# A change to a kernel

A Trainium2 kernel in raw Bass for eight cores. Each change is traced through the code before it is run; then its result is given, and at the end why.

## The reference

~~~python
import jax, jax.numpy as jnp
from jax import lax
import numpy as np
D_MODEL = 1024
BATCH = 16
SEQ = 2048
DEPTH = 2
N_MIXERS = 2
N_HGRN_LAYERS = (DEPTH + N_MIXERS - 1) // N_MIXERS
N_CONV_LAYERS = DEPTH // N_MIXERS
MEM_LEN = 256
HGRN_HEADS = 8
HGRN_DIM = D_MODEL // HGRN_HEADS
HGRN_CHUNK = 64
CONV_WIDTH = 31
XATTN_HEADS = 4
XATTN_DIM = D_MODEL // XATTN_HEADS
D_FF = 2816
RMS_EPS = 1e-6
LN_EPS = 1e-5
kernel_name = "hgrn2_conformer_conv_interleaved_macaron_memxattn"
def rms_norm(x, g):
    xf = x.astype(jnp.float32)
    y = xf * lax.rsqrt(jnp.mean(xf * xf, axis=-1, keepdims=True) + RMS_EPS)
    return (y * g.astype(jnp.float32)).astype(x.dtype)
def layer_norm(x, g, b):
    xf = x.astype(jnp.float32)
    mu = jnp.mean(xf, axis=-1, keepdims=True)
    var = jnp.mean(jnp.square(xf - mu), axis=-1, keepdims=True)
    y = (xf - mu) * lax.rsqrt(var + LN_EPS)
    return (y * g.astype(jnp.float32) + b.astype(jnp.float32)).astype(x.dtype)
def swiglu_ffn(h, w_in, w_out):
    gate, up = jnp.split(h @ w_in, 2, axis=-1)
    return (jax.nn.silu(gate) * up) @ w_out
def hgrn2_mixer(h, w_in, head_norm, w_out, lb):
    B, S, D = h.shape
    n_chunks = S // HGRN_CHUNK
    f32 = jnp.float32
    q, f, i, g = jnp.split(h @ w_in, 4, axis=-1)
    q = jax.nn.silu(q.astype(f32))
    ff = f.astype(f32)
    lbf = lb.astype(f32)
    log_forget = jnp.log(lbf + (1.0 - lbf) * jax.nn.sigmoid(ff))
    k = (1.0 - lbf) * jax.nn.sigmoid(-ff)
    v = i.astype(f32)
    def to_chunks(t):
        return t.reshape(B, n_chunks, HGRN_CHUNK, HGRN_HEADS, HGRN_DIM).transpose(1, 0, 3, 2, 4)
    causal = jnp.tril(jnp.ones((HGRN_CHUNK, HGRN_CHUNK), dtype=bool))
    def chunk_step(state, inp):
        qb, kb, vb, gb = inp
        G = jnp.cumsum(gb, axis=2)
        o_inter = jnp.einsum('bhtk,bhkv->bhtv', qb * jnp.exp(G), state)
        diff = G[:, :, :, None, :] - G[:, :, None, :, :]
        decay = jnp.exp(jnp.where(causal[None, None, :, :, None], diff, -jnp.inf))
        scores = jnp.einsum('bhtk,bhsk,bhtsk->bhts', qb, kb, decay)
        o_intra = jnp.einsum('bhts,bhsv->bhtv', scores, vb)
        G_last = G[:, :, -1:, :]
        k_dec = kb * jnp.exp(G_last - G)
        new_state = state * jnp.exp(G_last[:, :, 0, :, None]) + jnp.einsum('bhsk,bhsv->bhkv', k_dec, vb)
        return new_state, o_inter + o_intra
    state0 = jnp.zeros((B, HGRN_HEADS, HGRN_DIM, HGRN_DIM), f32)
    _, o = lax.scan(chunk_step, state0, (to_chunks(q), to_chunks(k), to_chunks(v), to_chunks(log_forget)))
    o = o.transpose(1, 0, 3, 2, 4).reshape(B, S, HGRN_HEADS, HGRN_DIM).astype(h.dtype)
    o = rms_norm(o, head_norm.reshape(HGRN_HEADS, HGRN_DIM)).reshape(B, S, D)
    o = o * jax.nn.silu(g)
    return o @ w_out
def conformer_conv_mixer(h, w_in, b_in, dw, dw_b, ln_g, ln_b, w_out, b_out):
    D = h.shape[-1]
    a, gate = jnp.split(h @ w_in + b_in, 2, axis=-1)
    u = a * jax.nn.sigmoid(gate)
    u = lax.conv_general_dilated(
        u, dw.astype(u.dtype)[:, None, :], window_strides=(1,),
        padding=[(CONV_WIDTH - 1, 0)],
        dimension_numbers=('NWC', 'WIO', 'NWC'), feature_group_count=D) + dw_b
    u = jax.nn.silu(layer_norm(u, ln_g, ln_b))
    return u @ w_out + b_out
def memory_cross_attention(h, mem_n, wq, wkv, wo):
    B, S, D = h.shape
    q = (h @ wq).reshape(B, S, XATTN_HEADS, XATTN_DIM)
    k, v = jnp.split(mem_n @ wkv, 2, axis=-1)
    k = k.reshape(B, MEM_LEN, XATTN_HEADS, XATTN_DIM)
    v = v.reshape(B, MEM_LEN, XATTN_HEADS, XATTN_DIM)
    s = jnp.einsum('bshd,bmhd->bhsm', q, k).astype(jnp.float32) * (XATTN_DIM ** -0.5)
    p = jax.nn.softmax(s, axis=-1).astype(v.dtype)
    o = jnp.einsum('bhsm,bmhd->bshd', p, v).reshape(B, S, D)
    return o @ wo
def setup_inputs(seed: int = 0) -> dict:
    key = jax.random.key(seed)
    ks = iter(jax.random.split(key, 40))
    D, F, L = D_MODEL, D_FF, DEPTH
    nA, nB = N_HGRN_LAYERS, N_CONV_LAYERS
    def w(shape, fan_in):
        return jax.random.normal(next(ks), shape, jnp.float32) * (fan_in ** -0.5)
    def gain(shape):
        return 1.0 + 0.02 * jax.random.normal(next(ks), shape, jnp.float32)
    def bias(shape):
        return 0.02 * jax.random.normal(next(ks), shape, jnp.float32)
    return {
        "x": jax.random.normal(next(ks), (BATCH, SEQ, D), jnp.float32),
        "mem": jax.random.normal(next(ks), (BATCH, MEM_LEN, D), jnp.float32),
        "ffn1_norm": gain((L, D)),
        "ffn1_w_in": w((L, D, 2 * F), D),
        "ffn1_w_out": w((L, F, D), F),
        "mix_norm": gain((L, D)),
        "hgrn_w_in": w((nA, D, 4 * D), D),
        "hgrn_head_norm": gain((nA, D)),
        "hgrn_w_out": w((nA, D, D), D),
        "hgrn_lb_logits": 0.1 * jax.random.normal(next(ks), (nA + 1, D), jnp.float32),
        "conv_w_in": w((nB, D, 2 * D), D),
        "conv_b_in": bias((nB, 2 * D)),
        "conv_dw": w((nB, CONV_WIDTH, D), CONV_WIDTH),
        "conv_dw_b": bias((nB, D)),
        "conv_ln_g": gain((nB, D)),
        "conv_ln_b": bias((nB, D)),
        "conv_w_out": w((nB, D, D), D),
        "conv_b_out": bias((nB, D)),
        "xattn_norm": gain((L, D)),
        "xattn_wq": w((L, D, D), D),
        "xattn_wkv": w((L, D, 2 * D), D),
        "xattn_wo": w((L, D, D), D),
        "ffn2_norm": gain((L, D)),
        "ffn2_w_in": w((L, D, 2 * F), D),
        "ffn2_w_out": w((L, F, D), F),
        "mem_norm": gain((D,)),
        "final_norm": gain((D,)),
    }
def reference(x, mem, ffn1_norm, ffn1_w_in, ffn1_w_out, mix_norm,
              hgrn_w_in, hgrn_head_norm, hgrn_w_out, hgrn_lb_logits,
              conv_w_in, conv_b_in, conv_dw, conv_dw_b, conv_ln_g, conv_ln_b, conv_w_out, conv_b_out,
              xattn_norm, xattn_wq, xattn_wkv, xattn_wo,
              ffn2_norm, ffn2_w_in, ffn2_w_out, mem_norm, final_norm):
    mem_n = rms_norm(mem, mem_norm)
    lower_bounds = jnp.cumsum(jax.nn.softmax(hgrn_lb_logits.astype(jnp.float32), axis=0), axis=0)
    h = x
    for layer in range(DEPTH):
        h = h + 0.5 * swiglu_ffn(rms_norm(h, ffn1_norm[layer]), ffn1_w_in[layer], ffn1_w_out[layer])
        hn = rms_norm(h, mix_norm[layer])
        j = layer // N_MIXERS
        if layer % N_MIXERS == 0:
            mixed = hgrn2_mixer(hn, hgrn_w_in[j], hgrn_head_norm[j], hgrn_w_out[j], lower_bounds[j])
        else:
            mixed = conformer_conv_mixer(hn, conv_w_in[j], conv_b_in[j], conv_dw[j], conv_dw_b[j],
                                         conv_ln_g[j], conv_ln_b[j], conv_w_out[j], conv_b_out[j])
        h = h + mixed.astype(h.dtype)
        h = h + memory_cross_attention(rms_norm(h, xattn_norm[layer]), mem_n,
                                       xattn_wq[layer], xattn_wkv[layer], xattn_wo[layer])
        h = h + 0.5 * swiglu_ffn(rms_norm(h, ffn2_norm[layer]), ffn2_w_in[layer], ffn2_w_out[layer])
    return rms_norm(h, final_norm)
~~~

## The kernel

This version passes the check below. Parts that the changes do not touch are left out, as marked.

~~~python
import numpy as np
import concourse.bass as bass
import concourse.mybir as mybir
from concourse.bass_utils import run_bass_kernel_spmd
F32 = mybir.dt.float32
BF16 = mybir.dt.bfloat16
AF = mybir.ActivationFunctionType
ALU = mybir.AluOpType
D = 1024
KC = 8
FF = 2816
FC = 22
# ... lines 13 to 16 left out
RMS_EPS = 1e-6
# ... lines 18 to 38 left out
    def matmul(self, out, lhsT, rhs, start, stop):
        k = 4.0 if rhs.dtype == F32 else 1.0
        self._set(max(60.0, k * cols(rhs) * 0.4167 + 4), 230.0)
    def transpose(self, out, in_, identity):
        k = 4.0 if in_.dtype == F32 else 1.0
        self._set(max(60.0, k * in_.shape[0] * 0.4167 + 8), 230.0)
    def activation(self, out, in_, func, bias=0.0, scale=1.0, accum_out=None):
        p = sum(0.0 if type(a) in (int, float) else 93.0 for a in (bias, scale))
        q = 0.0 if accum_out is None else 190.0
        self._set(90 + p + q + 0.833 * cols(in_), 180.0, TABLES.get(func, 0))
    def _dve(self, n, rate, fixed=160.0):
        self._set(fixed + n * rate, 90.0)
    def tensor_tensor(self, out, in0, in1, op):
        self._dve(cols(out), 0.52 if narrow(out, in0, in1) else 1.04)
    def scalar_tensor_tensor(self, out, in0, scalar, in1, op0, op1):
        self._dve(cols(out), 1.04, 120.0 if cols(out) <= 128 else 160.0)
    def tensor_scalar(self, out, in0, scalar1, scalar2, op0, op1=None):
        two = 0.5 if onchip(out, in0) else 1.0
        self._dve(cols(out), 1.04 * two * (0.5 if narrow(out, in0) else 1.0))
    def tensor_copy(self, out, in_):
        two = 0.5 if onchip(out, in_) else 1.0
        self._dve(cols(out), 1.04 * two * (0.5 if narrow(out, in_) else 1.0))
    def reciprocal(self, out, in_):
        self._dve(cols(out), 6.25)
    def tensor_tensor_scan(self, out, data0, data1, initial, op0, op1):
        self._dve(cols(out), 2.12)
    def tensor_reduce(self, out, in_, op, axis):
        self._dve(cols(in_), 1.04)
    def memset(self, ap, value):
        self._dve(cols(ap), 0.52)
    def affine_select(self, out, in_, pattern, compare_op, fill, base, channel_multiplier):
        self._dve(cols(out), 1.04)
    def dma_start(self, out, in_, allow_slow_non_contiguous=False):
        n = out.shape[0] * cols(out)
        self._set(60.0, 2000.0 + n * 4 / 230.0)
# ... lines 74 to 106 left out
class Prog:
# ... lines 108 to 125 left out
    def op(self, eng, fn, reads=(), writes=(), dma=False):
        idx = len(self.ops)
        deps = set()
        for k in reads:
            w = self.last_w.get(k)
            if w is not None:
                deps.add(w)
        for k in writes:
            w = self.last_w.get(k)
            if w is not None:
                deps.add(w)
            deps.update(self.readers.get(k, ()))
        for k in reads:
            self.readers.setdefault(k, []).append(idx)
        for k in writes:
            self.last_w[k] = idx
            self.readers[k] = []
        deps.discard(idx)
        m = self.meter
        fn(m)
        busy, late = m.busy, m.late
        if dma and eng == "pool":
            busy = 900.0
        elif eng == "pool":
            busy *= 2.0
        self.ops.append(dict(eng=eng, fn=fn, deps=deps, dma=dma, signal=False, busy=busy, late=late, table=m.table))
        return idx
# ... lines 153 to 156 left out
        after = [[] for _ in range(n)]
# ... lines 158 to 160 left out
        at = [0.0] * n
# ... lines 162 to 217 left out
    def emit(self, sems, dma_sems):
# ... lines 219 to 228 left out
        half = len(dma_sems) // 2
        slot_rr = {"sp": 0, "pool": 0}
        for e in ENGS:
            for o in per_eng[e]:
                if o["dma"]:
# ... lines 234 to 237 left out
                    o["sem"] = ("dma", s)
# ... lines 239 to 243 left out
        def semobj(s):
            return dma_sems[s[1]] if s[0] == "dma" else sems[s[1]]
# ... lines 246 to 277 left out
class ABuf:
# ... lines 279 to 289 left out
    def keys(self, lo=0, hi=None):
        hi = self.n if hi is None else hi
        b0 = self.off + lo * self.esz
        b1 = self.off + hi * self.esz
        return [("pg", i) for i in range(b0 // PG, (b1 - 1) // PG + 1)]
# ... lines 295 to 302 left out
    def take(self, n, dtype):
        esz = 4 if dtype == F32 else 2
        nb = (n * esz + PG - 1) // PG * PG
        assert self.off + nb <= self.nbytes, ("arena overflow", self.off, nb, self.nbytes)
        b = ABuf(self.arena, self.off, n, dtype)
        self.off += nb
        return b
def build(T=2048, NSEQ=2, stages=None, dump=None):
    NT = T // 128
    NB = T // 512
    ALL = ["ffn1_0", "mix_0", "xattn_0", "ffn2_0", "ffn1_1", "mix_1", "xattn_1", "ffn2_1", "final"]
    stages = ALL if stages is None else stages
    nc = bass.Bass("TRN2", target_bir_lowering=False)
    def din(name, shape):
        return nc.dram_tensor(name, list(shape), F32, kind="ExternalInput").ap()
# ... lines 318 to 325 left out
    hg_wout_d = din("hgrn_w_out", [1, D, D])
# ... lines 327 to 334 left out
    cv_bout_d = din("conv_b_out", [1, D])
    xa_norm_d = din("xattn_norm", [2, D])
    xa_wq_d = din("xattn_wq", [2, D, D])
    xa_wkv_d = din("xattn_wkv", [2, D, 2 * D])
    xa_wo_d = din("xattn_wo", [2, D, D])
    mem_norm_d = din("mem_norm", [D])
    fin_norm_d = din("final_norm", [D])
# ... lines 342 to 348 stand in the diff
        def sb(name, shape, dt):
            return es.enter_context(nc.sbuf_tensor(name, list(shape), dt))
        h = sb("h", [128, NT, D], F32)
# ... lines 352 to 358 stand in the diff
        onesf = sb("onesf", [128, 128], F32)
        maskT = sb("maskT", [128, 128], BF16)
        rmask = sb("rmask", [128, 512], F32)
        stat = sb("stat", [128, 3, 32], F32)
# ... lines 363 to 371 stand in the diff
        block = es.enter_context(nc.Block())
        P = Prog()
        CV = Carver(arena, ARENA_B)
        CV.base = HNT_B
        hnT_buf = ABuf(arena, 0, KC * T, BF16)
        hnT = hnT_buf.ap.rearrange("p (c t) -> p c t", t=T)
        memt_buf = ABuf(arena, ARENA_B - 8192, 2 * D, F32)
# ... lines 379 to 385 stand in the diff
            return ps[:, b, :]
        def psb16(b):
            return ps[:, b, :].bitcast(BF16)
        for blk in range(NB):
            P.op("sp", lambda e, blk=blk: e.dma_start(out=h[:, blk * 4:(blk + 1) * 4, :], in_=x_d[0, blk * 512:(blk + 1) * 512, :].rearrange("(t p) d -> p t d", p=128)),
                 writes=[("h", blk * 4 + i) for i in range(4)], dma=True)
        P.op("pool", lambda e: e.memset(identf[:], 0.0), writes=["identf"])
        P.op("pool", lambda e: e.affine_select(out=identf[:], in_=identf[:], pattern=[[-1, 128]], compare_op=ALU.not_equal, fill=1.0, base=0, channel_multiplier=1), reads=["identf"], writes=["identf"])
        P.op("pool", lambda e: e.tensor_copy(out=ident[:], in_=identf[:]), reads=["identf"], writes=["ident"])
        P.op("pool", lambda e: e.memset(onesf[:], 1.0), writes=["onesf"])
        P.op("pool", lambda e: e.tensor_copy(out=ones[:], in_=onesf[:]), reads=["onesf"], writes=["ones"])
        P.op("pool", lambda e: e.affine_select(out=onesf[:], in_=onesf[:], pattern=[[1, 128]], compare_op=ALU.is_ge, fill=0.0, base=0, channel_multiplier=-1), reads=["onesf"], writes=["onesf"])
# ... lines 398 to 405 stand in the diff
        load_vec(V_L1, hg_lb_d[1])
        load_vec(V_HN, hg_hn_d[0])
        load_vec(V_BA, cv_bin_d[0, 0:D])
        load_vec(V_BG, cv_bin_d[0, D:2 * D])
        load_vec(V_DWB, cv_dwb_d[0])
        load_vec(V_LNG, cv_lng_d[0])
        load_vec(V_LNB, cv_lnb_d[0])
# ... lines 413 to 419 stand in the diff
            P.op("pe", lambda e, c=c: e.transpose(out=ps[:, b0, c * 32:c * 32 + CW], in_=dwtok[:, c * 128:(c + 1) * 128], identity=identf[0:CW, 0:CW]), reads=dwtok_buf.keys() + ["identf"], writes=psk(b0))
        P.op("dve", lambda e: e.tensor_copy(out=dwT[:], in_=ps[:, b0, 0:256].rearrange("p (c j) -> p c j", j=32)[:, :, 0:CW]), reads=psk(b0), writes=["dwT"])
        def load_gain(slot, src):
# ... lines 423 to 430 stand in the diff
        def begin_norm(gain_src):
            g = gslot[0] % 2
            gslot[0] += 1
            load_gain(g, gain_src)
            return g
        def block_rstd(blk):
# ... lines 437 to 439 left out
            P.op("act", lambda e: e.activation(out=stat[:, 1, c0:c0 + 4], in_=stat[:, 0, c0:c0 + 4], func=AF.Sqrt, bias=RMS_EPS, scale=1.0 / D), reads=[("ss", c) for c in range(c0, c0 + 4)], writes=[("sd", blk)])
            P.op("dve", lambda e: e.reciprocal(out=stat[:, 2, c0:c0 + 4], in_=stat[:, 1, c0:c0 + 4]), reads=[("sd", blk)], writes=[("rstd", blk)])
        def norm_block(blk, g, skip_rstd=False):
            if not skip_rstd:
                block_rstd(blk)
            for tt in range(blk * 4, blk * 4 + 4):
                s = tt % 2
                P.op("dve", lambda e, tt=tt, s=s: e.scalar_tensor_tensor(out=hn_tok[:, s, :], in0=h[:, tt, :], scalar=stat[:, 2, tt:tt + 1], in1=gB[:, g, :], op0=ALU.mult, op1=ALU.mult),
                     reads=[("h", tt), ("rstd", blk), ("gB", g)], writes=[("hn_tok", s)])
                b = P.bank()
                for c in range(KC):
                    P.op("pe", lambda e, c=c, s=s, b=b: e.transpose(out=psb16(b)[:, c * 128:(c + 1) * 128], in_=hn_tok[:, s, c * 128:(c + 1) * 128], identity=ident[:]),
                         reads=[("hn_tok", s), "ident"], writes=psk(b))
                eng = "act" if tt % 2 == 0 else "dve"
                if eng == "act":
                    fn = lambda e, tt=tt, b=b: e.activation(out=hnT[:, :, tt * 128:(tt + 1) * 128], in_=psb16(b).rearrange("p (c t) -> p c t", t=128), func=AF.Copy)
                else:
                    fn = lambda e, tt=tt, b=b: e.tensor_copy(out=hnT[:, :, tt * 128:(tt + 1) * 128], in_=psb16(b).rearrange("p (c t) -> p c t", t=128))
                P.op(eng, fn, reads=psk(b), writes=[k for c in range(KC) for k in hnT_buf.keys(c * T + tt * 128, c * T + (tt + 1) * 128)])
        fin_stage = [ABuf(arena, ARENA_B - 16384 + i * 4096, D, F32) for i in range(2)]
        fin_i = [0]
        def final_block(blk, g, sq_i):
            block_rstd(blk)
            for tt in range(blk * 4, blk * 4 + 4):
                fs = fin_stage[fin_i[0] % 2]
                fin_i[0] += 1
                P.op("dve", lambda e, tt=tt, fs=fs: e.scalar_tensor_tensor(out=fs.ap, in0=h[:, tt, :], scalar=stat[:, 2, tt:tt + 1], in1=gB[:, g, :], op0=ALU.mult, op1=ALU.mult),
                     reads=[("h", tt), ("rstd", blk), ("gB", g)], writes=fs.keys())
                P.op("sp", lambda e, tt=tt, fs=fs: e.dma_start(out=y_d[sq_i, tt * 128:(tt + 1) * 128, :], in_=fs.ap), reads=fs.keys(), writes=[("y", sq_i, tt)], dma=True)
# ... lines 469 to 473 left out
        def wload(dst_ap, src_ap, wkeys):
            P.op("pool", lambda e: e.dma_start(out=dst_ap, in_=src_ap), writes=wkeys, dma=True)
        def add_to_h(tt, half, b):
            P.op("dve", lambda e: e.tensor_tensor(out=h[:, tt, half * 512:(half + 1) * 512], in0=psb(b), in1=h[:, tt, half * 512:(half + 1) * 512], op=ALU.add),
                 reads=psk(b) + [("h", tt)], writes=[("h", tt)])
        def emit_ffn(which, layer, hook):
# ... lines 480 to 482 left out
            NS = 3
            wi = [CV.take(KC * 512, BF16) for _ in range(NS)]
            wo = [CV.take(2 * D, BF16) for _ in range(NS)]
# ... lines 486 to 513 left out
            def outproj(g, blk, a):
# ... lines 515 to 517 left out
                for t4 in range(4):
                    tt = blk * 4 + t4
                    for half in range(2):
                        bo = P.bank()
# ... lines 522 to 540 left out
        def emit_xattn(layer, hook):
# ... lines 542 to 546 left out
            wo = CV.take(KC * D, BF16)
# ... lines 548 to 647 left out
        def emit_conv(hook):
# ... lines 649 to 727 left out
            def normalize_chunk(c):
                n = c % 2
                P.op("dve", lambda e: e.tensor_tensor(out=nrm[n].ap, in0=u2v[:, c, :], in1=meanB.ap, op=ALU.subtract), reads=u2.keys(c * 512, (c + 1) * 512) + meanB.keys(), writes=nrm[n].keys())
                P.op("dve", lambda e: e.tensor_tensor(out=nrm[n].ap, in0=nrm[n].ap, in1=rstdB.ap, op=ALU.mult), reads=nrm[n].keys() + rstdB.keys(), writes=nrm[n].keys())
                P.op("dve", lambda e: e.tensor_scalar(out=nrm[n].ap, in0=nrm[n].ap, scalar1=vecs[:, V_LNG, c:c + 1], scalar2=vecs[:, V_LNB, c:c + 1], op0=ALU.mult, op1=ALU.add),
                     reads=nrm[n].keys() + [("vec", V_LNG), ("vec", V_LNB)], writes=nrm[n].keys())
                P.op("act", lambda e: e.activation(out=yTv[:, c, :], in_=nrm[n].ap, func=AF.Silu), reads=nrm[n].keys(), writes=yT.keys(c * 512, (c + 1) * 512))
            for blk in range(NB):
                bs = P.bank(pin=True)
                bq = P.bank(pin=True)
                pend_stats = [None]
                for c in range(KC):
                    d, dgv = next_dg[0]
                    if not (blk == NB - 1 and c == KC - 1):
# ... lines 742 to 748 left out
                    if pend_out[0] is not None:
                        normalize_chunk(c)
                    P.op("dve", lambda e, b=b, c=c: e.tensor_scalar(out=u2v[:, c, :], in0=psb(b), scalar1=vecs[:, V_DWB, c:c + 1], scalar2=None, op0=ALU.add), reads=psk(b) + [("vec", V_DWB)], writes=u2.keys(c * 512, (c + 1) * 512))
                    P.op("act", lambda e, c=c, d=d: e.activation(out=u2b[d].ap, in_=u2v[:, c, :], func=AF.Copy), reads=u2.keys(c * 512, (c + 1) * 512), writes=u2b[d].keys())
                    P.op("act", lambda e, c=c, d=d: e.activation(out=sq[d].ap, in_=u2v[:, c, :], func=AF.Square), reads=u2.keys(c * 512, (c + 1) * 512), writes=sq[d].keys())
                    if pend_out[0] is not None and c == KC - 1:
                        conv_outproj(pend_out[0])
                        pend_out[0] = None
                    def stats_mm(bs=bs, bq=bq, c=c, d=d):
                        P.op("pe", lambda e: e.matmul(psb(bs), lhsT=ones[:], rhs=u2b[d].ap, start=(c == 0), stop=(c == KC - 1)), reads=u2b[d].keys() + ["ones"], writes=psk(bs))
                        P.op("pe", lambda e: e.matmul(psb(bq), lhsT=ones[:], rhs=sq[d].ap, start=(c == 0), stop=(c == KC - 1)), reads=sq[d].keys() + ["ones"], writes=psk(bq))
                    if pend_stats[0] is not None:
# ... lines 761 to 763 left out
                P.op("act", lambda e, bs=bs: e.activation(out=meanB.ap, in_=psb(bs), func=AF.Copy, scale=1.0 / D), reads=psk(bs), writes=meanB.keys())
                P.op("dve", lambda e: e.tensor_tensor(out=tmpB.ap, in0=meanB.ap, in1=meanB.ap, op=ALU.mult), reads=meanB.keys(), writes=tmpB.keys())
                P.op("dve", lambda e, bq=bq: e.scalar_tensor_tensor(out=tmpB.ap, in0=psb(bq), scalar=1.0 / D, in1=tmpB.ap, op0=ALU.mult, op1=ALU.subtract), reads=psk(bq) + tmpB.keys(), writes=tmpB.keys())
                P.unpin(bs)
                P.unpin(bq)
                P.op("act", lambda e: e.activation(out=tmpB.ap, in_=tmpB.ap, func=AF.Sqrt, bias=LN_EPS), reads=tmpB.keys(), writes=tmpB.keys())
                P.op("dve", lambda e: e.reciprocal(out=rstdB.ap, in_=tmpB.ap), reads=tmpB.keys(), writes=rstdB.keys())
                pend_out[0] = blk
            if hasattr(hook, "pre"):
                for blk in range(NB - 1):
                    hook.pre(blk)
            for c in range(KC):
                normalize_chunk(c)
            conv_outproj(pend_out[0])
            if hasattr(hook, "pre"):
                hook.pre(NB - 1)
            for blk in range(NB):
# ... lines 781 to 958 stand in the diff
        for sq_i in range(NSEQ):
            if any(st.startswith("xattn") for st in stages):
                g = gslot[0] % 2
                gslot[0] += 1
                load_gain(g, mem_norm_d)
                P.op("sp", lambda e, sq_i=sq_i: e.dma_start(out=memt[:], in_=mem_d[sq_i].rearrange("(t p) d -> p t d", p=128)), writes=memt_buf.keys(), dma=True)
                for mt in range(2):
                    norm_stats(memt[:, mt, :], 16 + mt, memt_buf.keys())
                P.op("act", lambda e: e.activation(out=stat[:, 1, 16:18], in_=stat[:, 0, 16:18], func=AF.Sqrt, bias=RMS_EPS, scale=1.0 / D), reads=[("ss", 16), ("ss", 17)], writes=[("sd", "m")])
                P.op("dve", lambda e: e.reciprocal(out=stat[:, 2, 16:18], in_=stat[:, 1, 16:18]), reads=[("sd", "m")], writes=[("rstd", "m")])
                for mt in range(2):
                    s = mt % 2
                    P.op("dve", lambda e, mt=mt, s=s, g=g: e.scalar_tensor_tensor(out=hn_tok[:, s, :], in0=memt[:, mt, :], scalar=stat[:, 2, 16 + mt:17 + mt], in1=gB[:, g, :], op0=ALU.mult, op1=ALU.mult),
                         reads=memt_buf.keys() + [("rstd", "m"), ("gB", g)], writes=[("hn_tok", s)])
                    b = P.bank()
                    for c in range(KC):
                        P.op("pe", lambda e, c=c, s=s, b=b: e.transpose(out=psb16(b)[:, c * 128:(c + 1) * 128], in_=hn_tok[:, s, c * 128:(c + 1) * 128], identity=ident[:]),
                             reads=[("hn_tok", s), "ident"], writes=psk(b))
                    P.op("dve", lambda e, mt=mt, b=b: e.tensor_copy(out=memnT[:, :, mt * 128:(mt + 1) * 128], in_=psb16(b).rearrange("p (c t) -> p c t", t=128)), reads=psk(b), writes=["memnT"])
# ... lines 978 to 988 left out
            def store_block(blk, sq_i=sq_i):
                for tt in range(blk * 4, blk * 4 + 4):
                    P.op("sp", lambda e, tt=tt: e.dma_start(out=y_d[sq_i, tt * 128:(tt + 1) * 128, :], in_=h[:, tt, :]), reads=[("h", tt)], writes=[("y", sq_i, tt)], dma=True)
            def load_x_block(sq, blk):
                P.op("sp", lambda e: e.dma_start(out=h[:, blk * 4:(blk + 1) * 4, :], in_=x_d[sq, blk * 512:(blk + 1) * 512, :].rearrange("(t p) d -> p t d", p=128)),
                     writes=[("h", blk * 4 + i) for i in range(4)], dma=True)
# ... lines 995 to 1005 left out
            if not seq_stages:
                hk = tail_hook_factory()
                for blk in range(NB):
# ... lines 1009 to 1047 left out
def kernel(**inputs):
    arrs = {k: np.ascontiguousarray(np.asarray(inputs[k], dtype=np.float32)) for k in _IN_NAMES}
    B, T, _ = arrs["x"].shape
# ... lines 1051 to 1060 left out
~~~

## The check

Each version is built for the chip and then run in the instruction-level simulator with its race detector on. The run must end, and the outputs must be finite and agree with the reference within bounds. A version can fail by a data race, a semaphore race, a deadlock, NaN or inf, wrong values, a read of memory that it has not written, or a refusal by the build. The simulator fills memory that was never written with NaN and refuses most reads of bytes that still belong to an earlier tile. The race detector takes semaphore waits and drains, with what follows from them, as order. Queue order serves between TensorE's matmuls and transposes, except in the row-tile case below; on another engine it does not order a compute instruction's write after an earlier compute instruction's read, whatever the distance. It also counts as data races, when nothing orders them, two engines on one PSUM bank and 32-partition quadrant, reads included; two matmuls from different row tiles of one tiling mode into one bank and quadrant; and two Pool instructions in which different Q7 cores both read or both write the same 16 partitions, the cores being counted from each operand's start partition. A wait on an engine's compute instruction covers its earlier compute instructions. Most reads of SBUF or PSUM bytes last written under another tensor's name are refused, padding included.

## Change 1, to the kernel above

~~~diff
--- before.py
+++ after.py
@@ -342,7 +342,7 @@
     y_d = nc.dram_tensor("y", [NSEQ, T, D], F32, kind="ExternalOutput").ap()
     dbg_d = nc.dram_tensor("dbg", [128, 8, 512], F32, kind="ExternalOutput").ap() if dump is not None else None
     HNT_B = KC * T * 2
-    ARENA_B = HNT_B + 84 * 1024
+    ARENA_B = HNT_B + 87 * 1024
     from contextlib import ExitStack
     es = ExitStack()
     with es:
@@ -352,7 +352,7 @@
         arena = sb("arena", [128, ARENA_B // 4], F32)
         gB = sb("gB", [128, 2, D], F32)
         hn_tok = sb("hn_tok", [128, 2, D], BF16)
-        junk = sb("junk", [128, 2, D], BF16)
+        junk = sb("junk", [128, D], BF16)
         ident = sb("ident", [128, 128], BF16)
         identf = sb("identf", [128, 128], F32)
         ones = sb("ones", [128, 128], BF16)
@@ -363,9 +363,7 @@
         vecs = sb("vecs", [128, 16, 8], F32)
         dwT = sb("dwT", [128, KC, CW], F32)
         memnT = sb("memnT", [128, KC, MEM], BF16)
-        stf = sb("stf", [128, 128], F32)
-        stb = sb("stb", [128, 128], BF16)
-        sttmp = sb("sttmp", [128, 128], F32)
+        eg = sb("eg", [128, 3, 4], F32)
         ps = es.enter_context(nc.psum_tensor("ps", [128, 8, 512], F32))
         sems = {e: es.enter_context(nc.semaphore("s_" + e)) for e in ENGS}
         dma_sems = [es.enter_context(nc.semaphore("dq%d" % i)) for i in range(24)]
@@ -379,7 +377,7 @@
         memt = memt_buf.ap.rearrange("p (t d) -> p t d", d=D)
         dwtok_buf = ABuf(arena, ARENA_B - 8192 - 4096, D, F32)
         dwtok = dwtok_buf.ap[0:CW, :]
-        V_LB, V_OML, V_NOML, V_HN, V_BA, V_BG, V_DWB, V_LNG, V_LNB, V_L0, V_L1 = range(11)
+        V_LB, V_OML, V_NOML, V_HN, V_BA, V_BG, V_DWB, V_LNG, V_LNB, V_L0, V_L1, V_BT, V_NH, V_LC = range(14)
         def psk(b):
             return [("ps", b)]
         def psb(b):
@@ -398,8 +396,6 @@
         P.op("pool", lambda e: e.tensor_copy(out=maskT[:], in_=onesf[:]), reads=["onesf"], writes=["maskT"])
         P.op("pool", lambda e: e.memset(rmask[:], 1.0), writes=["rmask"])
         P.op("pool", lambda e: e.memset(rmask[:].rearrange("p (c t) -> p c t", t=128)[:, :, 0:1], 0.0), reads=["rmask"], writes=["rmask"])
-        P.op("pool", lambda e: e.memset(stf[:], 0.0), writes=["stf"])
-        P.op("pool", lambda e: e.memset(stb[:], 0.0), writes=["stb"])
         def load_vec(slot, src):
             P.op("sp", lambda e: e.dma_start(out=vecs[:, slot, :], in_=src.rearrange("(c p) -> p c", p=128), allow_slow_non_contiguous=True), writes=[("vec", slot)], dma=True)
         load_vec(V_L0, hg_lb_d[0])
@@ -413,7 +409,9 @@
         P.op("dve", lambda e: e.tensor_tensor(out=vecs[:, V_LB, :], in0=vecs[:, V_L0, :], in1=vecs[:, V_L1, :], op=ALU.subtract), reads=[("vec", V_L0), ("vec", V_L1)], writes=[("vec", V_LB)])
         P.op("act", lambda e: e.activation(out=vecs[:, V_LB, :], in_=vecs[:, V_LB, :], func=AF.Sigmoid), reads=[("vec", V_LB)], writes=[("vec", V_LB)])
         P.op("dve", lambda e: e.tensor_scalar(out=vecs[:, V_OML, :], in0=vecs[:, V_LB, :], scalar1=-1.0, scalar2=1.0, op0=ALU.mult, op1=ALU.add), reads=[("vec", V_LB)], writes=[("vec", V_OML)])
-        P.op("dve", lambda e: e.tensor_scalar(out=vecs[:, V_NOML, :], in0=vecs[:, V_LB, :], scalar1=1.0, scalar2=-1.0, op0=ALU.mult, op1=ALU.add), reads=[("vec", V_LB)], writes=[("vec", V_NOML)])
+        P.op("dve", lambda e: e.tensor_scalar(out=vecs[:, V_NH, :], in0=vecs[:, V_OML, :], scalar1=-0.5, scalar2=None, op0=ALU.mult), reads=[("vec", V_OML)], writes=[("vec", V_NH)])
+        P.op("dve", lambda e: e.tensor_tensor(out=vecs[:, V_BT, :], in0=vecs[:, V_LB, :], in1=vecs[:, V_NH, :], op=ALU.subtract), reads=[("vec", V_LB), ("vec", V_NH)], writes=[("vec", V_BT)])
+        P.op("act", lambda e: e.activation(out=vecs[:, V_LC, :], in_=vecs[:, V_OML, :], func=AF.Ln, scale=0.5), reads=[("vec", V_OML)], writes=[("vec", V_LC)])
         P.op("sp", lambda e: e.dma_start(out=dwtok[:], in_=cv_dw_d[0]), writes=dwtok_buf.keys(), dma=True)
         b0 = P.bank()
         for c in range(KC):
@@ -423,8 +421,7 @@
             P.op("sp", lambda e: e.dma_start(out=gB[:, slot, :], in_=src.partition_broadcast(128)), writes=[("gB", slot)], dma=True)
         gslot = [0]
         def norm_stats(src_tile_ap, col, rkeys):
-            js = col % 2
-            P.op("act", lambda e: e.activation(out=junk[:, js, :], in_=src_tile_ap, func=AF.Square, accum_out=stat[:, 0, col:col + 1]), reads=rkeys, writes=[("ss", col), ("junk", js)])
+            P.op("act", lambda e: e.activation(out=junk[:], in_=src_tile_ap, func=AF.Square, accum_out=stat[:, 0, col:col + 1]), reads=rkeys, writes=[("ss", col), "junk"])
         def norm_rstd(n):
             P.op("act", lambda e: e.activation(out=stat[:, 1, 0:n], in_=stat[:, 0, 0:n], func=AF.Sqrt, bias=RMS_EPS, scale=1.0 / D), reads=[("ss", c) for c in range(n)], writes=["sd"])
             P.op("dve", lambda e: e.reciprocal(out=stat[:, 2, 0:n], in_=stat[:, 1, 0:n]), reads=["sd"], writes=["rstd"])
@@ -781,178 +778,159 @@
                 hook(blk)
         def emit_hgrn(hook):
             CV.reset()
+            GH = 4
+            NWO = 5
             wi = [CV.take(KC * 512, BF16) for _ in range(2)]
-            wo = [CV.take(D, BF16) for _ in range(3)]
-            NSL = 2
-            SQ = [CV.take(512, F32) for _ in range(NSL)]
-            SG = [CV.take(512, F32) for _ in range(NSL)]
-            A = [CV.take(512, F32) for _ in range(NSL)]
-            Bf = [CV.take(512, F32) for _ in range(NSL)]
-            Cf = [CV.take(512, F32) for _ in range(NSL)]
-            qs = [CV.take(512, BF16) for _ in range(NSL)]
-            gs = [CV.take(512, BF16) for _ in range(NSL)]
-            qg = [CV.take(512, BF16) for _ in range(NSL)]
-            kg = [CV.take(512, BF16) for _ in range(NSL)]
-            vt = [CV.take(512, BF16) for _ in range(NSL)]
-            scT = [CV.take(512, BF16) for _ in range(NSL)]
-            kgt = [CV.take(512, BF16) for _ in range(NSL)]
-            dSe = [CV.take(512, F32) for _ in range(NSL)]
-            stF = [CV.take(512, F32) for _ in range(NSL)]
-            stB = [CV.take(512, BF16) for _ in range(NSL)]
+            wo = [CV.take(D, BF16) for _ in range(NWO)]
+            ogT = [[CV.take(512, BF16) for _ in range(NB)] for _ in range(GH)]
+            SQ = [CV.take(512, F32) for _ in range(2)]
+            A = [CV.take(512, F32) for _ in range(2)]
+            Bf = [CV.take(512, F32) for _ in range(2)]
+            Cf = [CV.take(512, F32) for _ in range(2)]
+            gs = [CV.take(512, BF16) for _ in range(3)]
+            qg = [CV.take(512, BF16) for _ in range(3)]
+            vt = [CV.take(512, BF16) for _ in range(3)]
+            kg = [CV.take(512, BF16) for _ in range(2)]
+            kgt = [CV.take(512, BF16) for _ in range(2)]
+            scT = [CV.take(512, BF16) for _ in range(2)]
+            U = [CV.take(512, F32) for _ in range(2)]
+            Sb = [CV.take(512, BF16) for _ in range(2)]
             sqo = [CV.take(512, BF16) for _ in range(2)]
-            rsB = [CV.take(512, F32) for _ in range(2)]
-            og = [CV.take(512, F32) for _ in range(2)]
-            ogT = [CV.take(512, BF16) for _ in range(2)]
+            rs = [CV.take(512, F32) for _ in range(2)]
             def load_head(hd):
                 s = hd % 2
                 v = wi[s].ap.rearrange("p (a k n) -> p a k n", a=4, n=128)
-                for a in range(4):
+                for a in (1, 0, 3, 2):
                     wload(v[:, a], hg_win_d[0][:, a * D + hd * 128:a * D + (hd + 1) * 128].rearrange("(k p) n -> p k n", p=128), wi[s].keys(a * KC * 128, (a + 1) * KC * 128))
-                wload(wo[hd % 3].ap, hg_wout_d[0][hd * 128:(hd + 1) * 128, :], wo[hd % 3].keys())
-            def proj(hd, blk, u):
+                wload(wo[hd % NWO].ap, hg_wout_d[0][hd * 128:(hd + 1) * 128, :], wo[hd % NWO].keys())
+            def quad(buf):
+                return buf.ap.rearrange("p (t n) -> p t n", n=128)
+            def proj(i):
+                hd, blk = units[i]
                 s = hd % 2
+                t, u = i % 2, i % 3
                 v = wi[s].ap.rearrange("p (a k n) -> p a k n", a=4, n=128)
-                lbc = vecs[:, V_LB, hd:hd + 1]
-                omlc = vecs[:, V_OML, hd:hd + 1]
-                nomlc = vecs[:, V_NOML, hd:hd + 1]
                 def grp(a):
                     bb = P.bank()
                     for k in range(KC):
-                        P.op("pe", lambda e, bb=bb, a=a, k=k: e.matmul(psb(bb), lhsT=v[:, a, k, :], rhs=hnT[:, k, blk * 512:(blk + 1) * 512], start=(k == 0), stop=(k == KC - 1)),
+                        P.op("pe", lambda e, k=k: e.matmul(psb(bb), lhsT=v[:, a, k, :], rhs=hnT[:, k, blk * 512:(blk + 1) * 512], start=(k == 0), stop=(k == KC - 1)),
                              reads=wi[s].keys(a * KC * 128, (a + 1) * KC * 128) + hnT_keys(blk), writes=psk(bb))
                     return bb
                 bf = grp(1)
+                P.op("act", lambda e: e.activation(out=A[t].ap, in_=psb(bf), func=AF.Tanh, scale=-0.5), reads=psk(bf), writes=A[t].keys())
+                yield
                 bq = grp(0)
+                P.op("act", lambda e: e.activation(out=SQ[t].ap, in_=psb(bq), func=AF.Silu), reads=psk(bq), writes=SQ[t].keys())
                 bgt = grp(3)
-                P.op("act", lambda e: e.activation(out=A[u].ap, in_=psb(bf), func=AF.Sigmoid), reads=psk(bf), writes=A[u].keys())
-                P.op("act", lambda e: e.activation(out=SQ[u].ap, in_=psb(bq), func=AF.Sigmoid), reads=psk(bq), writes=SQ[u].keys())
-                P.op("act", lambda e: e.activation(out=SG[u].ap, in_=psb(bgt), func=AF.Sigmoid), reads=psk(bgt), writes=SG[u].keys())
-                P.op("act", lambda e: e.activation(out=Bf[u].ap, in_=A[u].ap, func=AF.Ln, scale=omlc, bias=lbc), reads=A[u].keys() + [("vec", V_LB), ("vec", V_OML)], writes=Bf[u].keys())
-                P.op("dve", lambda e: e.tensor_tensor(out=SQ[u].ap, in0=psb(bq), in1=SQ[u].ap, op=ALU.mult), reads=psk(bq) + SQ[u].keys(), writes=SQ[u].keys())
-                P.op("dve", lambda e: e.tensor_tensor(out=gs[u].ap, in0=psb(bgt), in1=SG[u].ap, op=ALU.mult), reads=psk(bgt) + SG[u].keys(), writes=gs[u].keys())
-                P.op("pool", lambda e: e.tensor_scalar(out=A[u].ap, in0=A[u].ap, scalar1=nomlc, scalar2=omlc, op0=ALU.mult, op1=ALU.add), reads=A[u].keys() + [("vec", V_NOML), ("vec", V_OML)], writes=A[u].keys())
-                P.op("dve", lambda e: e.tensor_tensor_scan(out=Cf[u].ap, data0=rmask[:], data1=Bf[u].ap, initial=0.0, op0=ALU.mult, op1=ALU.add), reads=Bf[u].keys() + ["rmask"], writes=Cf[u].keys())
-                P.op("act", lambda e: e.activation(out=Bf[u].ap, in_=Cf[u].ap, func=AF.Exp), reads=Cf[u].keys(), writes=Bf[u].keys())
-                P.op("act", lambda e: e.activation(out=Cf[u].ap, in_=Cf[u].ap, func=AF.Exp, scale=-1.0), reads=Cf[u].keys(), writes=Cf[u].keys())
-                P.op("pool", lambda e: e.tensor_tensor(out=qg[u].ap, in0=SQ[u].ap, in1=Bf[u].ap, op=ALU.mult), reads=SQ[u].keys() + Bf[u].keys(), writes=qg[u].keys())
-                P.op("pool", lambda e: e.tensor_tensor(out=kg[u].ap, in0=A[u].ap, in1=Cf[u].ap, op=ALU.mult), reads=A[u].keys() + Cf[u].keys(), writes=kg[u].keys())
+                P.op("act", lambda e: e.activation(out=gs[u].ap, in_=psb(bgt), func=AF.Silu), reads=psk(bgt), writes=gs[u].keys())
+                P.op("act", lambda e: e.activation(out=Bf[t].ap, in_=A[t].ap, func=AF.Ln, scale=vecs[:, V_NH, hd:hd + 1], bias=vecs[:, V_BT, hd:hd + 1]), reads=A[t].keys() + [("vec", V_NH), ("vec", V_BT)], writes=Bf[t].keys())
+                P.op("dve", lambda e: e.tensor_tensor_scan(out=Cf[t].ap, data0=rmask[:], data1=Bf[t].ap, initial=0.0, op0=ALU.mult, op1=ALU.add), reads=Bf[t].keys() + ["rmask"], writes=Cf[t].keys())
+                P.op("act", lambda e: e.activation(out=Bf[t].ap, in_=Cf[t].ap, func=AF.Exp), reads=Cf[t].keys(), writes=Bf[t].keys())
+                P.op("act", lambda e: e.activation(out=Cf[t].ap, in_=Cf[t].ap, func=AF.Exp, scale=-1.0, bias=vecs[:, V_LC, hd:hd + 1]), reads=Cf[t].keys() + [("vec", V_LC)], writes=Cf[t].keys())
+                P.op("dve", lambda e: e.scalar_tensor_tensor(out=kg[t].ap, in0=A[t].ap, scalar=1.0, in1=Cf[t].ap, op0=ALU.add, op1=ALU.mult), reads=A[t].keys() + Cf[t].keys(), writes=kg[t].keys())
+                P.op("pool", lambda e: e.tensor_tensor(out=qg[u].ap, in0=SQ[t].ap, in1=Bf[t].ap, op=ALU.mult), reads=SQ[t].keys() + Bf[t].keys(), writes=qg[u].keys())
+                P.op("pool", lambda e: e.tensor_copy(out=eg[:, u, :], in_=quad(Bf[t])[:, :, 127]), reads=Bf[t].keys(), writes=[("eg", u)])
                 yield
                 bv = P.bank()
                 for t4 in range(4):
                     for k in range(KC):
                         P.op("pe", lambda e, t4=t4, k=k: e.matmul(ps[:, bv, t4 * 128:(t4 + 1) * 128], lhsT=hnT[:, k, blk * 512 + t4 * 128:blk * 512 + (t4 + 1) * 128], rhs=v[:, 2, k, :], start=(k == 0), stop=(k == KC - 1)),
                              reads=wi[s].keys(2 * KC * 128, 3 * KC * 128) + hnT_keys(blk), writes=psk(bv))
-                P.op("dve", lambda e: e.tensor_copy(out=vt[u].ap, in_=psb(bv)), reads=psk(bv), writes=vt[u].keys())
-                if dump is not None and hd == dump[0] and blk == dump[1]:
-                    for di_, bufd in enumerate((A[u], Bf[u], Cf[u], qg[u], kg[u], vt[u], gs[u])):
-                        P.op("pool", lambda e, di_=di_, bufd=bufd: e.dma_start(out=dbg_d[:, di_, :], in_=bufd.ap), reads=bufd.keys(), writes=[("dbg", di_)], dma=True)
+                P.op("act", lambda e: e.activation(out=vt[u].ap, in_=psb(bv), func=AF.Copy), reads=psk(bv), writes=vt[u].keys())
                 yield
-            ri = [0]
-            def rec(hd, blk, u):
-                s = hd % 2
-                vtv = vt[u].ap.rearrange("p (t n) -> p t n", n=128)
-                scTv = scT[u].ap.rearrange("p (t n) -> p t n", n=128)
-                dSev = dSe[u].ap.rearrange("p (t n) -> p t n", n=128)
-                stFv = stF[u].ap.rearrange("p (t n) -> p t n", n=128)
-                stBv = stB[u].ap.rearrange("p (t n) -> p t n", n=128)
-                if blk == 0:
-                    carry_f, carry_b, carry_k = stf[:], stb[:], ["stf", "stb"]
-                else:
-                    pf = stF[1 - u].ap.rearrange("p (t n) -> p t n", n=128)
-                    pb = stB[1 - u].ap.rearrange("p (t n) -> p t n", n=128)
-                    carry_f, carry_b, carry_k = pf[:, 3, :], pb[:, 3, :], stF[1 - u].keys() + stB[1 - u].keys()
+            def rec(i):
+                hd, blk = units[i]
+                t, u = i % 2, i % 3
+                pt, pu = (i - 1) % 2, (i - 1) % 3
+                vtv, scTv, kgtv, Uv, Sbv = quad(vt[u]), quad(scT[t]), quad(kgt[t]), quad(U[t]), quad(Sb[t])
                 bsc = P.bank()
                 for c in range(4):
                     cs = slice(c * 128, (c + 1) * 128)
-                    P.op("pe", lambda e, cs=cs: e.matmul(ps[:, bsc, cs], lhsT=kg[u].ap[:, cs], rhs=qg[u].ap[:, cs], start=True, stop=True), reads=kg[u].keys() + qg[u].keys(), writes=psk(bsc))
+                    P.op("pe", lambda e, cs=cs: e.matmul(ps[:, bsc, cs], lhsT=kg[t].ap[:, cs], rhs=qg[u].ap[:, cs], start=True, stop=True), reads=kg[t].keys() + qg[u].keys(), writes=psk(bsc))
                 bkt = P.bank()
                 for c in range(4):
                     cs = slice(c * 128, (c + 1) * 128)
-                    P.op("pe", lambda e, cs=cs: e.transpose(out=psb16(bkt)[:, cs], in_=kg[u].ap[:, cs], identity=ident[:]), reads=kg[u].keys() + ["ident"], writes=psk(bkt))
-                P.op("dve", lambda e: e.tensor_tensor(out=scTv, in0=ps[:, bsc, :].rearrange("p (t n) -> p t n", n=128), in1=maskT[:, None, :].to_broadcast([128, 4, 128]), op=ALU.mult), reads=psk(bsc) + ["maskT"], writes=scT[u].keys())
-                P.op("act", lambda e: e.activation(out=kgt[u].ap, in_=psb16(bkt)[:, 0:512], func=AF.Copy), reads=psk(bkt), writes=kgt[u].keys())
+                    P.op("pe", lambda e, cs=cs: e.transpose(out=psb16(bkt)[:, cs], in_=kg[t].ap[:, cs], identity=ident[:]), reads=kg[t].keys() + ["ident"], writes=psk(bkt))
+                P.op("dve", lambda e: e.tensor_copy(out=kgt[t].ap, in_=psb16(bkt)[:, 0:512]), reads=psk(bkt), writes=kgt[t].keys())
+                P.op("dve", lambda e: e.tensor_tensor(out=scTv, in0=ps[:, bsc, :].rearrange("p (t n) -> p t n", n=128), in1=maskT[:, None, :].to_broadcast([128, 4, 128]), op=ALU.mult), reads=psk(bsc) + ["maskT"], writes=scT[t].keys())
                 yield
                 bds = P.bank()
                 for c in range(4):
                     cs = slice(c * 128, (c + 1) * 128)
-                    P.op("pe", lambda e, c=c, cs=cs: e.matmul(ps[:, bds, cs], lhsT=kgt[u].ap[:, cs], rhs=vtv[:, c, :], start=True, stop=True), reads=kgt[u].keys() + vt[u].keys(), writes=psk(bds))
-                egls = [Bf[u].ap[:, c * 128 + 127:c * 128 + 128] for c in range(4)]
+                    P.op("pe", lambda e, c=c, cs=cs: e.matmul(ps[:, bds, cs], lhsT=kgtv[:, c, :], rhs=vtv[:, c, :], start=True, stop=True), reads=kgt[t].keys() + vt[u].keys(), writes=psk(bds))
                 for c in range(4):
                     cs = slice(c * 128, (c + 1) * 128)
-                    P.op("dve", lambda e, c=c, cs=cs: e.tensor_scalar(out=dSev[:, c, :], in0=ps[:, bds, cs], scalar1=egls[c], scalar2=None, op0=ALU.mult), reads=psk(bds) + Bf[u].keys(), writes=dSe[u].keys(c * 128, (c + 1) * 128))
-                for c in range(4):
-                    prev = carry_f if c == 0 else stFv[:, c - 1, :]
-                    pk = carry_k if c == 0 else stF[u].keys((c - 1) * 128, c * 128)
-                    P.op("dve", lambda e, c=c, prev=prev: e.scalar_tensor_tensor(out=stFv[:, c, :], in0=prev, scalar=egls[c], in1=dSev[:, c, :], op0=ALU.mult, op1=ALU.add),
-                         reads=pk + Bf[u].keys() + dSe[u].keys(c * 128, (c + 1) * 128), writes=stF[u].keys(c * 128, (c + 1) * 128))
-                    P.op("dve", lambda e, c=c, prev=prev: e.scalar_tensor_tensor(out=stBv[:, c, :], in0=prev, scalar=egls[c], in1=dSev[:, c, :], op0=ALU.mult, op1=ALU.add),
-                         reads=pk + Bf[u].keys() + dSe[u].keys(c * 128, (c + 1) * 128), writes=stB[u].keys(c * 128, (c + 1) * 128))
+                    if c == 0 and blk == 0:
+                        P.op("dve", lambda e, cs=cs: e.tensor_copy(out=Uv[:, 0, :], in_=ps[:, bds, cs]), reads=psk(bds), writes=U[t].keys(0, 128))
+                        continue
+                    if c == 0:
+                        prev, prevk, sc, sck = quad(U[pt])[:, 3, :], U[pt].keys(384, 512), eg[:, pu, 3:4], ("eg", pu)
+                    else:
+                        prev, prevk, sc, sck = Uv[:, c - 1, :], U[t].keys((c - 1) * 128, c * 128), eg[:, u, c - 1:c], ("eg", u)
+                    P.op("dve", lambda e, c=c, cs=cs, prev=prev, sc=sc: e.scalar_tensor_tensor(out=Uv[:, c, :], in0=prev, scalar=sc, in1=ps[:, bds, cs], op0=ALU.mult, op1=ALU.add),
+                         reads=prevk + [sck] + psk(bds), writes=U[t].keys(c * 128, (c + 1) * 128))
+                P.op("pool", lambda e: e.tensor_tensor(out=Sbv, in0=Uv, in1=eg[:, u, :, None].to_broadcast([128, 4, 128]), op=ALU.mult), reads=U[t].keys() + [("eg", u)], writes=Sb[t].keys())
                 yield
                 bo = P.bank()
                 for c in range(4):
                     cs = slice(c * 128, (c + 1) * 128)
-                    P.op("pe", lambda e, c=c, cs=cs: e.matmul(ps[:, bo, cs], lhsT=vtv[:, c, :], rhs=scTv[:, c, :], start=True, stop=False), reads=vt[u].keys() + scT[u].keys(), writes=psk(bo))
-                    sb_prev = carry_b if c == 0 else stBv[:, c - 1, :]
-                    sk = carry_k if c == 0 else stB[u].keys((c - 1) * 128, c * 128)
-                    P.op("pe", lambda e, cs=cs, sb_prev=sb_prev: e.matmul(ps[:, bo, cs], lhsT=sb_prev, rhs=qg[u].ap[:, cs], start=False, stop=True), reads=sk + qg[u].keys(), writes=psk(bo))
-                o = ri[0] % 2
-                ri[0] += 1
-                P.op("act", lambda e: e.activation(out=sqo[o].ap, in_=psb(bo), func=AF.Square), reads=psk(bo), writes=sqo[o].keys())
+                    first = c == 0 and blk == 0
+                    P.op("pe", lambda e, c=c, cs=cs, first=first: e.matmul(ps[:, bo, cs], lhsT=vtv[:, c, :], rhs=scTv[:, c, :], start=True, stop=first), reads=vt[u].keys() + scT[t].keys(), writes=psk(bo))
+                    if first:
+                        continue
+                    pb, pbk = (quad(Sb[pt])[:, 3, :], Sb[pt].keys(384, 512)) if c == 0 else (Sbv[:, c - 1, :], Sb[t].keys((c - 1) * 128, c * 128))
+                    P.op("pe", lambda e, cs=cs, pb=pb: e.matmul(ps[:, bo, cs], lhsT=pb, rhs=qg[u].ap[:, cs], start=False, stop=True), reads=pbk + qg[u].keys(), writes=psk(bo))
+                P.op("act", lambda e: e.activation(out=sqo[t].ap, in_=psb(bo), func=AF.Square), reads=psk(bo), writes=sqo[t].keys())
+                yield
                 bs = P.bank()
-                P.op("pe", lambda e: e.matmul(psb(bs), lhsT=ones[:], rhs=sqo[o].ap, start=True, stop=True), reads=sqo[o].keys() + ["ones"], writes=psk(bs))
-                P.op("act", lambda e: e.activation(out=rsB[o].ap, in_=psb(bs), func=AF.Ln, bias=RMS_EPS, scale=1.0 / 128), reads=psk(bs), writes=rsB[o].keys())
-                P.op("act", lambda e: e.activation(out=rsB[o].ap, in_=rsB[o].ap, func=AF.Exp, scale=-0.5), reads=rsB[o].keys(), writes=rsB[o].keys())
-                P.op("dve", lambda e: e.tensor_tensor(out=og[o].ap, in0=psb(bo), in1=rsB[o].ap, op=ALU.mult), reads=psk(bo) + rsB[o].keys(), writes=og[o].keys())
-                P.op("dve", lambda e: e.scalar_tensor_tensor(out=ogT[o].ap, in0=og[o].ap, scalar=vecs[:, V_HN, hd:hd + 1], in1=gs[u].ap, op0=ALU.mult, op1=ALU.mult), reads=og[o].keys() + gs[u].keys() + [("vec", V_HN)], writes=ogT[o].keys())
-                rec_o[(hd, blk)] = o
+                P.op("pe", lambda e: e.matmul(psb(bs), lhsT=ones[:], rhs=sqo[t].ap, start=True, stop=True), reads=sqo[t].keys() + ["ones"], writes=psk(bs))
+                P.op("act", lambda e: e.activation(out=rs[t].ap, in_=psb(bs), func=AF.Ln, bias=RMS_EPS, scale=1.0 / 128), reads=psk(bs), writes=rs[t].keys())
+                P.op("act", lambda e: e.activation(out=rs[t].ap, in_=rs[t].ap, func=AF.Exp, scale=-0.5), reads=rs[t].keys(), writes=rs[t].keys())
+                P.op("pool", lambda e: e.tensor_tensor(out=rs[t].ap, in0=rs[t].ap, in1=gs[u].ap, op=ALU.mult), reads=rs[t].keys() + gs[u].keys(), writes=rs[t].keys())
+                dst = ogT[hd % GH][blk]
+                P.op("dve", lambda e: e.scalar_tensor_tensor(out=dst.ap, in0=psb(bo), scalar=vecs[:, V_HN, hd:hd + 1], in1=rs[t].ap, op0=ALU.mult, op1=ALU.mult), reads=psk(bo) + rs[t].keys() + [("vec", V_HN)], writes=dst.keys())
                 yield
-            rec_o = {}
-            def outp(hd, blk):
-                o = rec_o[(hd, blk)]
-                w = wo[hd % 3]
+            def outp(i):
+                hd, blk = units[i]
+                if hd % GH != GH - 1:
+                    return
                 for t4 in range(4):
                     tt = blk * 4 + t4
                     for half in range(2):
                         b = P.bank()
-                        P.op("pe", lambda e, b=b, t4=t4, half=half: e.matmul(psb(b), lhsT=ogT[o].ap[:, t4 * 128:(t4 + 1) * 128], rhs=w.ap[:, half * 512:(half + 1) * 512], start=True, stop=True),
-                             reads=ogT[o].keys() + w.keys(), writes=psk(b))
+                        for j in range(GH):
+                            w, src = wo[(hd - GH + 1 + j) % NWO], ogT[j][blk]
+                            P.op("pe", lambda e, b=b, t4=t4, half=half, j=j, w=w, src=src: e.matmul(psb(b), lhsT=src.ap[:, t4 * 128:(t4 + 1) * 128], rhs=w.ap[:, half * 512:(half + 1) * 512], start=(j == 0), stop=(j == GH - 1)),
+                                 reads=src.keys() + w.keys(), writes=psk(b))
                         add_to_h(tt, half, b)
-                    yield
+                    if t4 % 2:
+                        yield
                 if hd == KC - 1:
                     hook(blk)
-            def interleave(gens):
-                alive = [g for g in gens if g is not None]
-                while alive:
-                    for gen in list(alive):
-                        try:
-                            next(gen)
-                        except StopIteration:
-                            alive.remove(gen)
             units = [(hd, blk) for hd in range(KC) for blk in range(NB)]
+            n = len(units)
             load_head(0)
             def step(gen):
                 if gen is not None:
-                    try:
-                        next(gen)
-                    except StopIteration:
-                        pass
+                    next(gen, None)
             def drain(gen):
                 if gen is not None:
                     for _ in gen:
                         pass
-            n = len(units)
             for i in range(n + 2):
-                gp = proj(units[i][0], units[i][1], i % NSL) if i < n else None
-                gr = rec(units[i - 1][0], units[i - 1][1], (i - 1) % NSL) if 1 <= i <= n else None
-                go = outp(*units[i - 2]) if 2 <= i <= n + 1 else None
+                gp = proj(i) if i < n else None
+                gr = rec(i - 1) if 1 <= i <= n else None
+                go = outp(i - 2) if 2 <= i else None
+                step(gp)
+                step(gr)
+                step(go)
+                step(gp)
                 step(gr)
                 step(gr)
-                step(gp)
-                step(go)
                 step(go)
                 step(gp)
+                drain(gr)
                 drain(go)
-                drain(gr)
                 drain(gp)
                 if i < n and units[i][1] == 0 and units[i][0] + 1 < KC:
                     load_head(units[i][0] + 1)
~~~

### Trace

1. The diff in order, without judgement.
 - `ARENA_B` goes from 84 to 87 KiB above `HNT_B`, so `memt_buf`, `dwtok_buf` and `fin_stage` move up 3072 bytes.
 - `junk` becomes [128, D] with the single key "junk".
 - `stf`, `stb`, `sttmp` and their memsets go; `eg` [128, 3, 4] F32 arrives.
 - `vecs` gains V_BT, V_NH, V_LC (rows 11 to 13 of 16); V_NOML is no longer written.
 - `norm_stats` writes the one `junk`.
 - `emit_hgrn` is rewritten: new buffers, GH=4, NWO=5 slots for `wo`, projection through Tanh and Silu, state held as `U` and `Sb`, out-projection accumulated over four heads, and a new step order.

2. SBUF total in bytes. Arena 32768+89088=121856; h 65536; gB 8192; hn_tok 4096; junk 2048; ident 256; identf 512; ones 256; onesf 512; maskT 256; rmask 2048; stat 384; vecs 512; dwT 992; memnT 4096; eg 48. The sum is 211600. The Trainium skill gives about 208 KiB usable, 212992. The old sum was 211808, so the new one is smaller by 208 bytes.

3. Arena in `emit_hgrn`: wi 16384, wo 10240, ogT 16384, SQ/A/Bf/Cf 16384, gs/qg/vt 9216, kg/kgt/scT 6144, U 4096, Sb 2048, sqo 2048, rs 4096. The sum is 87040, below 89088. PG is not printed, but the old set would overflow 84 KiB at a page of 2048, so pages are at most 1024 and add no rounding here.

4. Is each new vector written before it is read? V_OML comes from V_LB, V_NH from V_OML, V_BT from both, and V_LC is `AF.Ln, scale=0.5` of V_OML. Each lists its sources under `reads`. No printed line reads V_NOML, `stf` or `stb` any more.

5. Is the algebra the same? A = tanh(-f/2), so sigmoid(f) = (1-A)/2. The Ln argument NH·A+BT equals lb+(1-lb)·sigmoid(f). `kg` is (A+1)·exp(-G+ln(0.5·oml)), which is k·exp(-G). U_c = eg_{c-1}·U_{c-1}+dS_c and S_c = eg_c·U_c, which is the old recurrence. At block 0 the c=0 copy stands for a zero state, and `if first: continue` skips the carry matmul. These agree.

6. Rotating buffers. At iteration i, `proj(i)` writes slots i%2 and i%3 while `rec(i-1)` reads (i-1)%2, (i-1)%3 and, through `pt, pu`, those of i-2. At i=5, `proj` writes kg[1] and eg[2]; `rec(4)` reads kg[0], eg[1], and U[1], eg[0] of unit 3. `proj` does not write U, and Sb[pt] is read before the next unit replaces it. No collision.

7. Does `bo` survive from its matmuls to the last DVE read? After it come `step(go)` (4 banks), `step(gp)` (bv), and `drain(gr)` (bs): six allocations in eight banks, if `P.bank` rotates, which is not printed. The hook runs in `drain(go)`, after that read. Inside the bank, each column range is started and then accumulated before the next range starts, so clearing `has_written` for the bank harms no open sum.

8. Operand legality. The Pool additions read SQ, Bf, U, eg, rs and gs, all SBUF. PSUM readers are ACT and DVE, with at most one PSUM tensor per DVE instruction. All operands start at partition 0. The strided copy `quad(Bf[t])[:, :, 127]` has shape [128, 4], as has `eg[:, u, :]`. The engine rules are satisfied.

9. `ogT[hd % GH][blk]`: head 4 overwrites head 0's slot. Unit (4, blk) is 16+blk, and its `rec` is emitted at iteration 17+blk; `outp` of (3, blk), unit 12+blk, is emitted at 14+blk. The reads come first, with three iterations to spare.

10. `wo` slots: are five enough? With T=2048, NB=4 and units number 32. `load_head(0)` precedes the loop; `load_head(hd + 1)` is emitted at the end of iteration i=4·hd:
 - i=0: head 1, slot 1.
 - i=4: head 2, slot 2.
 - i=8: head 3, slot 3.
 - i=12: head 4, slot 4.
 - i=16: head 5, slot 5%5=0.

 Slot 0 holds head 0 until the end of iteration 16. Who still needs it? `outp` for head 3 reads `wo[(hd - GH + 1 + j) % NWO]`, slots 0 to 3, and is emitted at i = 14, 15, 16, 17 for blocks 0, 1, 2, 3. Block 2's, at i=16, precedes `load_head(5)`, which stands at the end of the body. Block 3's, unit 15, comes at i=17, after it.

11. Could the dependency tracker rescue this? `Prog.op` takes `last_w` at registration. At i=17 the last writer of slot 0 is head 5's `wload`, so the matmul depends on that DMA and is ordered after it. There is no race: the matmul multiplies head 0's `ogT[0][3]` by rows 640 to 767 of `hgrn_w_out` instead of rows 0 to 127. All schedules that respect the tracked dependencies give the same result.

12. The old ring was safe: at i=4·hd, head hd+1 went to slot (hd+1)%3, while the outstanding `outp` used (hd-1)%3. The new consumer holds four old heads while two newer ones load, six live slots in five. For the last group, heads 4 to 7 use slots 4, 0, 1, 2 and nothing is loaded after head 7 in that call, so only block 3 at head 3 is hit.

13. Size of the error. Tokens 1536 to 2047 of each sequence get one head of eight projected through unrelated random rows. The wrong term and the missing term together carry about a quarter of the mixer output's variance, so roughly half its rms, added to h and carried through the later layers. The values stay finite; rounding of bf16 is far smaller.

14. Remaining places. `junk` under one key adds only ACT write-after-write edges. `wi[hd % 2]`: head 5 goes into slot 1 at the end of i=16, after `proj` of (3,3) at i=15. The hook for block blk rewrites hnT at i=30+blk, after `proj` of (7, blk) at 28+blk.

15. Weighing: space, legality and the other rings close, and the tracker orders every access seen. The one fault found is certain on every schedule: the fifth `wo` slot ring wraps one unit too early. The forecast is a run that ends with finite but wrong outputs in the last block of tokens.

Verdict before the run: it gives wrong values (chance of passing: 4 in 100).

### Result

The version gave wrong values.

~~~text
output 0 (16, 2048, 1024): relative error 1.344e-01 (under 2e-2 is asked for); farthest at (14, 1686, 109): -2.9455344676971436 for -1.0023987293243408
~~~

## Trying a fix

Steps 10 and 11 found this fault. The farthest element has token 1686, inside block 3 (1536 to 2047), whose head-0 term used head 5's rows. The 1.344e-01 covers the whole output. With the loads issued where they are, six live heads need six `wo` slots, so `NWO` becomes 6.

~~~diff
--- before.py
+++ after.py
@@ -780,5 +780,5 @@
             CV.reset()
             GH = 4
-            NWO = 5
+            NWO = 6
             wi = [CV.take(KC * 512, BF16) for _ in range(2)]
             wo = [CV.take(D, BF16) for _ in range(NWO)]
~~~

Head 5 goes to slot 5, and head 6 first reuses slot 0 after i=20, past head 3's last out-projection at i=17. Heads 4 to 7 use slots 4, 5, 0 and 1. The arena use rises from 87040 by 2048 to 89088 bytes, exactly the 87 KiB, which `take` allows; the SBUF total stays. Likely page rounding is nil. An exact fit or a hidden second fault is the remaining risk. Chance of passing: 94 in 100.

The patched version passed the check.

The run confirms that six `wo` slots remove the wrong values. The patched version was not run on a chip. The patch cures the fault and keeps the whole change. What it gives up is space: 87040 + 2048 = 89088 bytes leave the arena no spare byte in `emit_hgrn`. `take` raised no overflow, which bears out the forecast's "Likely page rounding is nil".

## Why change 1 failed

The printed slot arithmetic and the tracker decide the case. A slot may be loaded anew only after the last read of its old head has been registered, because `Prog.op` ties a later read to whichever load is then in `last_w`. Before the change, `outp` ran once per head and block with its own head's weights, so three slots sufficed. A chip obeying these dependencies would compute the same wrong sums (not run).

The trace in hindsight. Step 10 decided it, and step 11 rightly turned the overwrite into wrong values instead of a race.

Step 6 is false in its example: "`rec(4)` reads kg[0], eg[1], and U[1], eg[0] of unit 3". Unit 4 is (1, 0), so blk is 0, the c=0 branch copies from PSUM and continues, and U[1] and eg[0] are not read.

Step 7 rests on the unprinted `P.bank`, step 14's hnT remark on left-out hook lines, and step 13's size on an estimate. Step 3's figure leaves 2048 bytes, exactly what the sixth slot of the patched version takes.

To carry over. When a change delays the consumer of a rotating buffer by batching several units, list the iteration of each load and of the last read per slot: a tracker that takes the latest writer at registration will order the wrong load ahead without a race.
